# A change to a kernel

A Trainium2 kernel in raw Bass. Each change is traced through the code before it is run; then its result is given, and at the end why.

## The inputs

From the reference program:

~~~python
D_MODEL = 1024
BATCH = 1
SEQ = 256
DEPTH = 2
N_MIXERS = 2
N_HEADS = 16
HEAD_DIM = D_MODEL // N_HEADS
BLOCK_Q = 128
POOL_WINDOWS = (2, 4, 8, 16)
N_POOL_GROUPS = len(POOL_WINDOWS)
POOL_GROUP = D_MODEL // N_POOL_GROUPS
D_FF = 2816
PLE_DIM = 256
EPS = 1e-6
N_MIXERS_2 = 3
HEAD_DIM_2 = 64
N_HEADS_2 = D_MODEL // HEAD_DIM_2
D_FF_2 = 4 * D_MODEL
ROPE_THETA = 10000.0
NORM_EPS = 1e-6
NEG_INF = -1e30
NSA_KV_GROUPS = 4
NSA_CMP_LEN = 32
NSA_CMP_STRIDE = 16
NSA_CMP_HIDDEN = 4 * HEAD_DIM_2
NSA_SEL_LEN = 64
NSA_TOP_N = 16
NSA_WINDOW = 512
NSA_SEL_QBLOCK = 32
NSA_FORCE_BONUS = 1000.0
FOX_QBLOCK = 128
SWA_KV_HEADS = 2
SWA_WINDOW = 128
BAND_QBLOCK = 128
N_LAYERS_A = len(range(0, DEPTH, N_MIXERS_2))
N_LAYERS_B = len(range(1, DEPTH, N_MIXERS_2))
N_LAYERS_C = len(range(2, DEPTH, N_MIXERS_2))
_drawn_inputs = setup_inputs
def setup_inputs(seed=0):
    out = dict(first_inputs(seed))
    for name, value in second_inputs(seed + 1).items():
        if name != "x":
            out[name + "_2"] = value
    return out
def setup_inputs(seed=0):
    import zlib
    import numpy as np
    out = dict(_drawn_inputs(seed))
    spreads = {}
    factors = {'q_norm': 4.208, 'k_norm': 4.619, 'norm_ple': 5.321}
    for name, (base, spread) in spreads.items():
        noise = np.random.default_rng([zlib.crc32(name.encode()), seed]).standard_normal(out[name].shape)
        drawn = base * np.exp(spread * noise) if base else spread * noise
        out[name] = jnp.asarray(drawn.astype(out[name].dtype))
    for name, factor in factors.items():
        out[name] = (out[name] * factor).astype(out[name].dtype)
    return out
~~~

## The kernel

This version passes the check below. Parts that the changes do not touch are left out, as marked.

~~~python
from contextlib import ExitStack
import numpy as np
import concourse.bass as bass
from concourse import mybir
P = 128
TOKENS, DM = 256, 1024
TT = TOKENS // P
KC = DM // P
HEADS, DH = 16, 64
PAIRS = HEADS // 2
SLOT_HEAD = (0, 2, 1, 3)
PAIRED_HALVES = [(0, False), (2, True), (3, True), (1, False), (2, False), (0, True), (3, False), (1, True)]
GROUPS = 4
HG = HEADS // GROUPS
# ... lines 15 to 41 left out
for _name, _n in [("ident", P), ("after_neg", P), ("ones_neg", P), ("ones", P),
                  ("mask", 2 * P), ("cmp_mask", TT * CPAD),
                  ("cmp_valid", TT), ("head_block", HG), ("pick", HEADS)]:
# ... lines 45 to 63 left out
GATES = 5888
# ... lines 65 to 69 left out
NSA_ROUND = [("slc", 0), ("win", 0), ("cmp", None), ("slc", 1), ("win", 1)]
NSA_JOBS = 4 * len(NSA_ROUND)
def nsa_job(n):
    i, thread = divmod(n, 2)
    br, pair = NSA_ROUND[i % len(NSA_ROUND)]
    return thread, 2 * (i // len(NSA_ROUND)) + thread, br, pair
POST = ("nsa", "fox", "mlp")
class Signal:
    def __init__(self, nc, ctx, name, free=0):
        self.sem = ctx.enter_context(nc.semaphore(name))
        self.free = free
        self.seen = {}
    def due(self, who, step=1, turn=None):
        v = self.seen.get(who, 0 if who == "pe" else self.free) + step
        self.seen[who] = v
        if turn is not None:
            v = v + turn.i * turn.each[self]
        return self.sem, v
# ... lines 88 to 90 left out
def network_kernel(nc, stream, x_in, consts_in, cols_in, p_in, count_in, table_in, out):
    f32, f32r = mybir.dt.float32, mybir.dt.float32r
    ALU, ACT, AX = mybir.AluOpType, mybir.ActivationFunctionType, mybir.AxisListType
# ... lines 94 to 102 left out
    with ctx:
# ... lines 104 to 107 left out
        X = sb("X", KC * TOKENS)
# ... lines 109 to 118 left out
        ps = ctx.enter_context(nc.psum_tensor("ps", [P, 8 * 512], f32))
        def bank(b, a=0, n=512):
            return ps[:, b * 512 + a:b * 512 + a + n]
# ... lines 122 to 146 left out
        def two_banks(b):
            return ps[:, b * 512:(b + 2) * 512].rearrange("p (r x) -> p r x", r=2)
# ... lines 149 to 154 left out
        FORGET, PICK = hid_hi[:, 512:512 + TOKENS], hid_hi[:, 768:768 + HEADS]
        HEADS_1 = at(2048, 512)
        def K(name, a=0, n=None):
            o, m = CONST[name]
            return const[:, o + a:o + a + (m - a if n is None else n)]
# ... lines 160 to 162 left out
        def xs(c, n=1):
            return X[:, c * TOKENS:(c + n) * TOKENS]
# ... lines 165 to 185 left out
        ident = K("ident")
# ... lines 187 to 191 left out
        nmax, rsum, coefs = stat[:, 80:96], stat[:, 96:112], stat[:, 112:128]
        cq = stat[:, 128:160]
        def S(name, free=0):
            return Signal(nc, ctx, name, free)
        cols_in_done, const_in, x_in_done = S("cols_in_done"), S("const_in"), [S(f"x_in_done{i}") for i in range(4)]
        piece_in, piece_hi, piece_lo = [S(f"piece_in{k}") for k in range(KC + 4)], S("piece_hi"), S("piece_lo")
        row_in, out_done = S("row_in"), S("out_done")
        raw_in = [S(f"raw_in{r}") for r in range(RAW)]
        hi_done, lo_done, unit_used = S("hi_done"), S("lo_done"), S("unit_used")
        x_ready, normed, squares_ready = S("x_ready"), S("normed"), S("squares_ready")
        copied_act, copied_dve, turned = S("copied_act"), S("copied_dve"), S("turned")
        post_rstd, rows_copied = S("post_rstd"), S("rows_copied")
        squares_added, sums_full = S("squares_added"), S("sums_full")
        var_ready, rstd_ready, rstd_full, rstd_read = S("var_ready"), S("rstd_ready"), S("rstd_full"), S("rstd_read")
        hT_full, hT_hi_done, hT_ready = S("hT_full"), S("hT_hi_done"), S("hT_ready")
        gu_full, scaled, silu_done, second_scaled = S("gu_full"), S("scaled"), S("silu_done"), S("second_scaled")
        rows_ready, rows_turned = S("rows_ready"), S("rows_turned")
        hid_ready, hid_hi_done, hid_split = S("hid_ready"), S("hid_hi_done"), S("hid_split")
        acc_full = S("acc_full")
        proj_full, proj_free = S("proj_full"), [S("proj_free0", 3), S("proj_free1", 3)]
        p_hi_done, p_ready, sg_ready = S("p_hi_done"), S("p_ready"), S("sg_ready")
        u_hi_done, pool_full, pooled = S("u_hi_done"), S("pool_full"), S("pooled")
        sq_ready, ssq_ready, rstdq_ready, qn_ready = S("sq_ready"), S("ssq_ready"), S("rstdq_ready"), S("qn_ready")
        qk_full, tr_act, tr_dve = S("qk_full"), S("tr_act"), S("tr_dve")
# ... lines 216 to 221 stand in the diff
        cos_done, rot_full, rope_done, dup_full, dup_act, taken, nsa_v = (
            S("cos_done"), S("rot_full"), S("rope_done"), S("dup_full"), S("dup_act"), S("taken"), S("nsa_v"))
        gate_exp, gates_turned, hid_exp, masks_ready = S("gate_exp"), S("gates_turned"), S("hid_exp"), S("masks_ready")
        gatesT_ready, hidT_full, hidcV_ready, hid_cmp = S("gatesT_ready"), S("hidT_full"), S("hidcV_ready"), S("hid_cmp")
        gates_ready, win_tmp, win_hi, win_ready = S("gates_ready"), S("win_tmp"), S("win_hi"), S("win_ready")
        hidc_ready, cmp_full, cmp_kv = S("hidc_ready"), S("cmp_full"), S("cmp_kv")
        c_taken, forget_hi, forget_split = S("c_taken"), S("forget_hi"), S("forget_split")
        fl_soft, c_full, c_ready = S("fl_soft"), S("c_full"), S("c_ready")
        qk_taken, v_taken = S("qk_taken"), S("v_taken")
        aside_done = S("aside_done")
        act_step, dve_step, pool_step, odd_done = S("act_step"), S("dve_step"), S("pool_step"), S("odd_done")
        split = {"act": 0, "dve": 0}
        blocks_done = {"pe": 0, "act": 0, "dve": 0}
        def all_of(who, sigs, n):
            for s in sigs:
                s.due(who, n)
        block = ctx.enter_context(nc.Block())
        @block.sync
        def _(sp):
            view = stream.rearrange("(n r) p c -> n r p c", r=RAW)
            def first(r):
                sp.dma_start(raw[:, r * UNIT:(r + 1) * UNIT], view[0, r]).then_inc(raw_in[r].sem, 16)
# ... lines 244 to 266 left out
        def _(pe):
# ... lines 268 to 362 left out
            def spread(b):
                pe.wait_ge(*rstd_ready.due(me))
                for tok in range(TT):
                    mm = nc.tensor.matmul(bank(b, TOKENS + tok * P, P), rstd[:, tok:tok + 1].broadcast_to((P, P)), ident, start=True, stop=True, skip_group_check=True)
                mm.then_inc(rstd_full.sem, 1)
            def sums(s):
# ... lines 369 to 374 left out
                for tok in range(TT):
                    mm = nc.tensor.matmul(bank(7, tok * P, P), at(SQUARES + tok * P, P), K("ones"), start=tok == 0, stop=True, skip_group_check=True)
# ... lines 377 to 491 left out
            def stick(s, u0):
# ... lines 493 to 499 left out
                def scores(g):
# ... lines 501 to 504 left out
                    for s, later in PAIRED_HALVES:
                        h = HG * g + SLOT_HEAD[s]
# ... lines 507 to 515 left out
                def after(g):
# ... lines 517 to 520 left out
                    for b in range(2):
                        nc.tensor.matmul(bank(b), K("after_neg"), nA[:, b * 512:(b + 1) * 512], start=True, stop=False, skip_group_check=True)
                        for s in (2 * b, 2 * b + 1):
                            nc.tensor.matmul(A(0, s, P, P), K("ones_neg"), nB[:, s * P:(s + 1) * P], start=False, stop=True, skip_group_check=True)
                    nc.tensor.matmul(bank(2), K("after_neg"), nB, start=True, stop=True).then_inc(after_full.sem, 1)
# ... lines 526 to 529 left out
                def weighted(g):
# ... lines 531 to 534 left out
                    for pair in range(HG // 2):
                        for tile in range(TT):
                            for j in (2 * pair, 2 * pair + 1):
                                h, s = HG * g + j, SLOT_HEAD[j]
# ... lines 539 to 599 left out
            def fox(s, u0):
# ... lines 601 to 633 left out
                def forget_columns():
                    pe.wait_ge(*c_ready.due(me))
                    for tok in range(TT):
                        mm = nc.tensor.transpose(bank(3, tok * HEADS, HEADS), MINUS_C[0:HEADS, tok * P:(tok + 1) * P], ident[0:HEADS, 0:HEADS])
                    mm.then_inc(c_full.sem, 1)
                def scores(g):
# ... lines 640 to 642 left out
                    for s in range(HG):
                        h = HG * g + SLOT_HEAD[s]
                        pick = PICK[:, h:h + 1].broadcast_to((P, P))
                        nc.tensor.matmul(A(0, s, 0, 256), pick, FORGET, start=s % 2 == 0, stop=False, skip_group_check=True)
                        nc.tensor.matmul(bank(2, s * P, P), pick, FORGET[:, 0:P], start=s == 0, stop=False, skip_group_check=True)
                    for s, first in PAIRED_HALVES:
                        h = HG * g + SLOT_HEAD[s]
# ... lines 650 to 658 left out
                def transposed(g):
                    pe.wait_ge(*pB_ready.due(me))
                    pe.wait_ge(*pA_ready.due(me))
                    for s in range(HG):
# ... lines 663 to 667 left out
                def weighted(g):
# ... lines 669 to 676 left out
                    for pair in range(HG // 2):
                        for tile in range(TT):
                            for j in (2 * pair, 2 * pair + 1):
                                h, s = HG * g + j, SLOT_HEAD[j]
# ... lines 681 to 720 left out
            def group_of(h):
                return h // (2 * HG) * 2 + h % 2
# ... lines 723 to 725 left out
            def nsa(s, u0):
                heads_before = hT_ready.seen[me] + KC
                def q_of(h, a):
                    return arena[rows_of(h), QT + (h // (2 * HG) * HG + h % HG // 2 * 2 + h // HG % 2) * TOKENS + a:][:, 0:P]
                def k_of(br, h, n):
                    return arena[rows_of(h), KT + (0 if br == "slc" else 512) + h // (2 * HG) * TOKENS:][:, 0:n]
                def v_of(br, h, tok):
                    return at(NSA_KV + (0 if br == "slc" else 512) + tok * 256 + group_of(h) * DH, DH)
# ... lines 734 to 789 left out
                def scores(n):
                    thread, g, br, pair = nsa_job(n)
                    a = 2 * thread
                    pe.wait_ge(rope_done.sem, {0: 3, 1: 4, 2: 5, 3: 5, 4: 5, 5: 6, 6: 6}.get(n // 2, 7))
                    if br == "cmp":
                        pe.wait_ge(cmp_kv.sem, 1)
                        for qt in range(TT):
                            for j in range(HG):
                                mm = nc.tensor.matmul(bank(a + j % 2, (qt * 2 + j // 2) * CPAD, CPAD), q_of(HG * g + j, qt * P), cmp_keys(HG * g + j), start=True, stop=True, skip_group_check=True)
# ... lines 799 to 802 left out
                    h = HG * g + 2 * pair
                    for r in range(2):
                        nc.tensor.matmul(bank(a + r, 0, 256), q_of(h + r, P), k_of(br, h + r, 256), start=True, stop=False, skip_group_check=True)
                    for r in range(2):
                        nc.tensor.matmul(bank(a + r, 256, P), q_of(h + r, 0), k_of(br, h + r, P), start=False, stop=False, skip_group_check=True)
                    mask = MASK_M.unsqueeze(1).broadcast_to((P, 2, P))
# ... lines 809 to 811 left out
                def transposed(n):
                    thread, g, br, pair = nsa_job(n)
                    a = 2 * thread
                    eA, eB = exps(n)
                    pe.wait_ge(*pA_ready.due(me))
                    if br == "cmp":
                        for qt in range(TT):
                            mm = nc.tensor.transpose(bank(a, 256 + qt * P, P), eA[:, qt * P:(qt + 1) * P], ident)
                    else:
                        pe.wait_ge(*pB_ready.due(me))
                        for r in range(2):
                            nc.tensor.transpose(bank(a, r * 256, P), eB[:, r * P:(r + 1) * P], ident)
# ... lines 824 to 826 left out
                def weighted(n, then=None):
                    thread, g, br, pair = nsa_job(n)
                    step = 2 * (n // 10) + pair
# ... lines 830 to 833 left out
                    pe.wait_ge(nsa_v.sem, 1 if br == "slc" else 2)
                    if step:
                        pe.wait_ge(hT_ready.sem, heads_before + step)
# ... lines 837 to 840 left out
                    for r in range(2):
                        h = HG * g + 2 * pair + r
                        rows = slice(DH * r, DH * r + DH)
                        nc.tensor.matmul(ps[rows, o:o + TOKENS], v_of(br, h, 0), tA[:, r * 256:(r + 1) * 256], start=br == "slc" and thread == 0, stop=False, skip_group_check=True)
                        nc.tensor.matmul(ps[rows, o + P:o + TOKENS], v_of(br, h, 1), tB[:, r * P:(r + 1) * P], start=False, stop=False, skip_group_check=True)
# ... lines 846 to 911 left out
                pe.wait_ge(gates_ready.sem, 1)
# ... lines 913 to 1002 left out
        def _(act):
# ... lines 1004 to 1015 left out
            def step(ins):
                ins.then_inc(act_step.sem, 1)
                act.wait_ge(*act_step.due(me))
# ... lines 1019 to 1042 left out
            def norm_rows(end, ahead, kind):
                split_to(end + ahead)
                for b in (0, 2, 1, 3):
# ... lines 1046 to 1049 left out
                    nc.scalar.activation(at(SQUARES + b * 512, 512), out_of(kind, b), ACT.Square, accum_out=row_squares[:, b:b + 1]).then_inc(squares_ready.sem, 1)
# ... lines 1051 to 1118 left out
            def stick(s, u0):
# ... lines 1120 to 1131 left out
                def logs(n):
# ... lines 1133 to 1137 left out
                    step(nc.scalar.activation(b, LOGW[n][1], ACT.Abs))
                    nc.scalar.activation(a, a, ACT.Exp, scale=-1.0)
                    step(nc.scalar.activation(b, b, ACT.Exp, scale=-1.0))
                    nc.scalar.activation(a, a, ACT.Ln, bias=1.0)
                    nc.scalar.activation(b, b, ACT.Ln, bias=1.0).then_inc(l_ready.sem, 1)
                def weights(n):
                    act.wait_ge(*warg_ready.due(me))
                    nc.scalar.activation(LOGW[n][0], LOGW[n][0], ACT.Exp)
                    nc.scalar.activation(LOGW[n][1], LOGW[n][1], ACT.Exp).then_inc(w_raw.sem, 1)
# ... lines 1147 to 1190 left out
            def fox(s, u0):
# ... lines 1192 to 1194 left out
                step(nc.scalar.activation(LOG1P, LOGF, ACT.Abs))
                step(nc.scalar.activation(LOG1P, LOG1P, ACT.Exp, scale=-1.0))
                nc.scalar.activation(LOG1P, LOG1P, ACT.Ln, bias=1.0).then_inc(l_ready.sem, 1)
                nc.scalar.activation(PICK, K("pick"), ACT.Copy)
# ... lines 1199 to 1205 left out
                def exponentials():
                    act.wait_ge(*max_ready.due(me))
                    for s in range(HG):
                        for qt in range(TT):
                            e = at(s * 256, 256) if qt else at(1024 + s * P, P)
                            c, to = qt * HG + s, qt * HG + SLOT_HEAD[s]
                            ins = nc.scalar.activation(e, e, ACT.Exp, bias=nmax[:, c:c + 1], accum_out=rsum[:, to:to + 1])
                    ins.then_inc(p_done.sem, 1)
# ... lines 1214 to 1247 left out
                exponentials()
                split_to(u0 + 19)
                copy_transposed()
                heads_high(3)
            def nsa(s, u0):
                def copy_duplicates(kv):
                    for b in range(2):
                        act.wait_ge(*dup_full.due(me))
                        src = bank(4 + b).rearrange("p (g t) -> p g t", g=2)
                        dst = at(NSA_DUP + kv * 1024 + b * 512, 512).rearrange("p (g t) -> p g t", g=2)
                        nc.scalar.activation(dst[0:DH], src[0:DH], ACT.Copy)
                        nc.scalar.activation(dst[DH:P, :, 0:TOKENS - 1], src[DH:P, :, 1:TOKENS], ACT.Copy).then_inc(dup_act.sem, 1)
                def windows_high(kv):
                    if kv:
                        act.wait_ge(unit_used.sem, u0 + 9)
                    else:
                        act.wait_ge(*win_tmp.due(me))
                    nc.scalar.activation(hid_hi[:, 0:NWIN * 16], at(NSA_WIN + kv * 16 * NWIN, NWIN * 16), ACT.Copy).then_inc(win_hi.sem, 1)
                def values(branch, used, b):
                    act.wait_ge(unit_used.sem, used)
                    for tok in range(TT):
                        ins = nc.scalar.activation(at(NSA_KV + branch * 512 + tok * 256, 256), bank(b, tok * 256, 256), ACT.Copy, scale=rstd[:, tok:tok + 1])
# ... lines 1270 to 1283 stand in the diff
                    ins.then_inc(p_done.sem, 1)
                def copy_turned(n):
                    thread, g, br, pair = nsa_job(n)
                    act.wait_ge(*t_full.due(me))
                    if br == "cmp":
                        nc.scalar.activation(cmp_turned(thread), bank(2 * thread, 256, 256), ACT.Copy).then_inc(tA_done.sem, 1)
                    else:
                        nc.scalar.activation(turned_of(n)[0], bank(2 * thread), ACT.Copy).then_inc(tA_done.sem, 1)
                def heads_high(q):
                    act.wait_ge(*hT_full.due(me))
                    if q == 0:
                        act.wait_ge(unit_used.sem, u0 + 15)
                    nc.scalar.activation(pair_of_chunks(hT_hi, q), bank(7).rearrange("p (a t) -> p a t", a=2), ACT.Copy).then_inc(hT_hi_done.sem, 1)
                def hidden_exp(kv):
                    act.wait_ge(unit_used.sem, u0 + 9 + 3 * kv)
                    nc.scalar.activation(HIDC[0:NWIN, kv * CMP_HID:(kv + 1) * CMP_HID], bank(5, 0, CMP_HID)[0:NWIN], ACT.Exp, scale=-1.0).then_inc(hid_exp.sem, 1)
                def hidden_keys():
                    act.wait_ge(*zeros_ready.due(me, 2))
                    act.wait_ge(*hidT_full.due(me))
                    for fc in range(2):
                        ins = nc.scalar.activation(HIDK[:, fc * P:(fc + 1) * P].rearrange("p (g c) -> p g c", g=GROUPS)[:, :, 0:NCMP],
                                                   bank(5, fc * 64, NWIN).rearrange("p (g c) -> p g c", g=GROUPS), ACT.Copy)
                    ins.then_inc(hid_cmp.sem, 1)
                nc.scalar.activation(IDENT_M, ident, ACT.Copy)
                nc.scalar.activation(MASK_M, K("mask", P, P), ACT.Copy).then_inc(masks_ready.sem, 1)
                nc.scalar.preload_act_table(ACT.Exp)
# ... lines 1310 to 1312 left out
                nc.scalar.activation(GATES_T[0:48], GATES_T[0:48], ACT.Exp, scale=-1.0).then_inc(gate_exp.sem, 1)
# ... lines 1314 to 1424 left out
        def _(dve):
# ... lines 1426 to 1435 left out
            def step(ins):
                ins.then_inc(dve_step.sem, 1)
                dve.wait_ge(*dve_step.due(me))
            def piece_low(k):
# ... lines 1440 to 1444 left out
                ins = nc.vector.tensor_tensor(unit_cols(w_lo, r, a * 512, 512), raw[:, r * UNIT + a * 512:r * UNIT + (a + 1) * 512],
# ... lines 1446 to 1451 left out
            def low(s, first, n=2):
                for c in range(first, first + n):
                    dve.wait_ge(*hT_hi_done.due(me))
                    nc.vector.scalar_tensor_tensor(chunk(hT_lo, c), xs(c), C("gains", s * KC + c, 1), f(chunk(hT_hi, c)), ALU.mult, ALU.subtract).then_inc(hT_ready.sem, 1)
            def add_squares(given):
                total = at(SQUARES, 512)
                for b in range(1, 4):
                    dve.wait_ge(squares_ready.sem, given + b + 1)
                    step(nc.vector.tensor_tensor(total, total, at(SQUARES + b * 512, 512), ALU.add))
                nc.vector.tensor_tensor(at(SQUARES, TOKENS), at(SQUARES, TOKENS), at(SQUARES + TOKENS, TOKENS), ALU.add).then_inc(squares_added.sem, 1)
            def mean_square(b):
                dve.wait_ge(*sums_full.due(me))
                nc.vector.tensor_scalar(var, ps[:, b * 512:b * 512 + TT * P:P], 1.0 / DM, EPS, ALU.mult, ALU.add).then_inc(var_ready.sem, 1)
# ... lines 1465 to 1468 left out
            def by_token(n):
                return R.unsqueeze(1).broadcast_to((P, n, TOKENS))
            def chunked(ap):
                return ap.rearrange("p (c t) -> p c t", t=TOKENS)
            def times_rstd(dst, src, scale=None):
                if scale is None:
                    return nc.vector.tensor_tensor(chunked(dst), chunked(src), by_token(2), ALU.mult)
                return nc.vector.scalar_tensor_tensor(chunked(dst), chunked(src), scale, by_token(2), ALU.mult, ALU.mult)
            def ffn(s, u0):
                def one(j, u, t=None):
# ... lines 1479 to 1483 left out
                    for tok in range(TT):
                        dve.wait_ge(*silu_done.due(me, turn=t))
                        ins = nc.vector.scalar_tensor_tensor(at(ACT_AT + tok * 256, 256), bank(b0 + tok, 256, 256), rstd[:, tok:tok + 1],
                                                             sil[:, tok * 256:(tok + 1) * 256], ALU.mult, ALU.mult)
# ... lines 1488 to 1513 left out
            def mlp(s, u0):
                second = at(ACT_AT + 512, 512)
                def one(j, ahead, t=None):
# ... lines 1517 to 1521 left out
                    nc.vector.tensor_tensor(at(ACT_AT, 512), second, second, ALU.mult).then_inc(hid_ready.sem, 1)
# ... lines 1523 to 1545 left out
            def add_to_x(s, kind, end, post):
                more = s + 1 < len(stages)
                if kind in POST:
                    split_to(end + (2 if kind == "nsa" else 3))
                    given = 4 * (s + 1 + post)
                    for tok in range(TT):
                        dve.wait_ge(squares_ready.sem, given + 2 * tok + 1)
                        nc.vector.tensor_copy(rows_of_out(tok), out_bank(tok))
                        step(nc.vector.tensor_scalar(half_var[:, tok:tok + 1], row_squares[:, tok:tok + 1], 1.0 / DM, EPS, ALU.mult, ALU.add))
                        dve.wait_ge(squares_ready.sem, given + 2 * tok + 2)
                        nc.vector.scalar_tensor_tensor(var[:, tok:tok + 1], row_squares[:, tok + 2:tok + 3], 1.0 / DM, half_var[:, tok:tok + 1],
                                                       ALU.mult, ALU.add).then_inc(var_ready.sem, 1)
# ... lines 1558 to 1562 left out
                    nc.vector.tensor_scalar(ROOTS[1], ident, rstd[:, 1:2], None, ALU.mult).then_inc(copied_dve.sem, 1)
                    def add(c):
                        if c % 2 == 0:
                            dve.wait_ge(*turned.due(me))
                        nc.vector.scalar_tensor_tensor(xs(c), turned_bank(c), C("post_gains", post * KC + c, 1), xs(c),
                                                       ALU.mult, ALU.add).then_inc(x_ready.sem, 1)
# ... lines 1569 to 1576 left out
                for b in range(4):
# ... lines 1578 to 1582 left out
                    if kind == "ple":
                        dve.wait_ge(*sg_ready.due(me))
                        step(nc.vector.tensor_tensor(at(b * 512, 512), at(b * 512, 512), acc, ALU.mult))
                        ins = nc.vector.tensor_tensor(xb, xb, at(b * 512, 512), ALU.add)
                    elif kind == "ffn":
                        ins = nc.vector.scalar_tensor_tensor(xb, acc, 0.5, xb, ALU.mult, ALU.add)
                    elif kind == "stick":
                        ins = nc.vector.tensor_tensor(xb, acc, xb, ALU.add)
                    else:
                        for c in (2 * b, 2 * b + 1):
                            ins = nc.vector.scalar_tensor_tensor(xs(c), bank(4 + b, (c % 2) * TOKENS, TOKENS), C("pool_scale", c, 1), xs(c), ALU.mult, ALU.add)
# ... lines 1594 to 1598 left out
            def evacuate(dst, done, parts=1, own=None):
# ... lines 1600 to 1604 left out
                nc.vector.tensor_scalar(dst, src, rstd[:, 1:2], None, ALU.mult).then_inc(proj_free[1].sem, 1)
# ... lines 1606 to 1615 left out
            def stick(s, u0):
                def keys(i, b):
                    for half in range(2):
                        dve.wait_ge(*qk_full.due(me))
                        nc.vector.tensor_scalar(at(i * DM + KT + half * 512, 512), bank(b + half), C("k_gain"), None, ALU.mult).then_inc(tr_dve.sem, 1)
                def head_sums():
                    dve.wait_ge(*sq_ready.due(me))
                    nc.vector.tensor_reduce(ssq, at(ACT_AT, DM).rearrange("p (a d) -> p a d", d=DH), AX.X, ALU.add).then_inc(ssq_ready.sem, 1)
                def normed_heads(off):
                    rows = at(off, DM).rearrange("p (a d) -> p a d", d=DH)
                    dve.wait_ge(*rstdq_ready.due(me))
                    nc.vector.tensor_tensor(rows, rows, rstdq.unsqueeze(2).broadcast_to((P, HEADS, DH)), ALU.mult).then_inc(qn_ready.sem, 1)
                def stay(n):
                    dve.wait_ge(*l_ready.due(me))
                    for nst, z, l in zip(NST[n % 2], LOGW[n], LOGS):
                        ins = nc.vector.scalar_tensor_tensor(nst, z, 0.0, l, ALU.max, ALU.add)
                    ins.then_inc(nst_raw.sem, 1)
                def log_sigmoid(n):
                    dve.wait_ge(*nst_raw.due(me))
                    for z, l in zip(LOGW[n], LOGS):
                        ins = nc.vector.scalar_tensor_tensor(z, z, 0.0, l, ALU.min, ALU.subtract)
# ... lines 1637 to 1687 left out
            def slots(ap):
                return ap.rearrange("p (pair odd) -> p odd pair", odd=2).unsqueeze(3)
            def fox(s, u0):
# ... lines 1691 to 1694 left out
                def masked_scores(g):
                    dve.wait_ge(*s_full.due(me))
                    for s in range(HG):
                        h = HG * g + SLOT_HEAD[s]
                        nc.vector.scalar_tensor_tensor(at(s * 256, 256), A(0, s, 0, 256), cq[:, HEADS + h:HEADS + h + 1], K("mask"), ALU.add, ALU.add)
                        ins = nc.vector.scalar_tensor_tensor(at(1024 + s * P, P), bank(2, s * P, P), cq[:, h:h + 1], K("mask", P, P), ALU.add, ALU.add)
                    step(ins)
                    nc.vector.tensor_reduce(nmax[:, 0:HG], at(1024, 512).rearrange("p (h k) -> p h k", h=HG), AX.X, ALU.max, negate=True)
                    nc.vector.tensor_reduce(nmax[:, HG:2 * HG], at(0, 1024).rearrange("p (h k) -> p h k", h=HG), AX.X, ALU.max, negate=True).then_inc(max_ready.sem, 1)
                def weights():
                    dve.wait_ge(*p_done.due(me))
                    nc.vector.reciprocal(coefs[:, 0:TT * HG], rsum[:, 0:TT * HG]).then_inc(coef_ready.sem, 1)
                    dve.wait_ge(*coef_ready.due(me))
                    A = at(0, 1024).rearrange("p (o a k) -> p o a k", o=2, a=2)
                    nc.vector.tensor_tensor(A, A, slots(coefs[:, HG:2 * HG]).broadcast_to((P, 2, 2, 2 * P)), ALU.mult).then_inc(pA_ready.sem, 1)
# ... lines 1710 to 1719 left out
                step(nc.vector.tensor_tensor(LOGF, bank(0, 0, TOKENS), R, ALU.mult))
# ... lines 1721 to 1723 left out
                step(nc.vector.scalar_tensor_tensor(LOGF, LOGF, 0.0, LOG1P, ALU.min, ALU.subtract))
                nc.vector.tensor_tensor_scan(MINUS_C, K("ones")[:, 0:1].broadcast_to((P, TOKENS)), LOGF, 0.0, ALU.mult, ALU.subtract).then_inc(c_ready.sem, 1)
# ... lines 1726 to 1731 left out
                nc.vector.tensor_scalar(cq, bank(3, 0, 2 * HEADS), -1.0, None, ALU.mult).then_inc(c_taken.sem, 1)
# ... lines 1733 to 1763 left out
            def nsa(s, u0):
                gates = at(GATES, 96).rearrange("p (t h x) -> p t h x", t=TT, x=3)
                cmp_rows = TT * HG
# ... lines 1767 to 1769 left out
                def rope(n, b, dst):
# ... lines 1771 to 1774 left out
                    step(nc.vector.tensor_tensor(x, bank(b).rearrange("p (c t) -> p c t", c=2),
                                                 table("sin").unsqueeze(1).broadcast_to((P, 2, TOKENS)), ALU.mult))
                    nc.vector.tensor_tensor(dst, dst, q, ALU.add).then_inc(rope_done.sem, 1)
                def windows(kv):
                    dve.wait_ge(*dup_act.due(me, 2))
                    hf = CMP_LEN // 2
                    pos = C("cmp_pos", kv * hf, hf).unsqueeze(2).unsqueeze(3).broadcast_to((P, hf, GROUPS, NCMP))
                    src = at(NSA_DUP + kv * 1024, 1024).rearrange("p (g b j) -> p j g b", g=GROUPS, j=CMP_STRIDE)[:, 0:CMP_STRIDE:2]
                    dst = at(NSA_WIN + kv * 16 * NWIN, 16 * NWIN).rearrange("p (j g b) -> p j g b", j=hf, g=GROUPS)
                    q = hf // 2
                    nc.vector.tensor_tensor(dst[:, 0:q], src[:, :, :, 0:NCMP], pos[:, 0:q], ALU.add)
                    nc.vector.tensor_tensor(dst[:, q:hf], src[:, :, :, 1:NCMP + 1], pos[:, q:hf], ALU.add).then_inc(win_tmp.sem, 1)
                def low_windows(kv):
                    dve.wait_ge(*win_hi.due(me))
                    nc.vector.tensor_tensor(hid_lo[:, 0:NWIN * 16], at(NSA_WIN + kv * NWIN * 16, NWIN * 16), f(hid_hi[:, 0:NWIN * 16]), ALU.subtract).then_inc(win_ready.sem, 1)
                def maxima(n):
                    thread, g, br, pair = nsa_job(n)
                    a, c = 2 * thread, 4 * thread
                    dve.wait_ge(*s_full.due(me))
                    if br == "cmp":
                        S = exps(n)[0][:, 0:256]
                        m3 = K("cmp_mask").rearrange("p (t c) -> p t c", t=TT)
                        for qt in range(TT):
                            ins = nc.vector.tensor_tensor(S[:, qt * P:(qt + 1) * P].rearrange("p (r j c) -> p r j c", r=2, j=2),
                                                          two_banks(a)[:, :, qt * 2 * CPAD:(qt + 1) * 2 * CPAD].rearrange("p r (j c) -> p r j c", j=2),
                                                          m3[:, qt:qt + 1, :].unsqueeze(1).broadcast_to((P, 2, 2, CPAD)), ALU.add)
                            if qt == TT - 1:
                                step(ins)
                        m, rows = nmax[:, 8:16], S.rearrange("p (a d) -> p a d", a=cmp_rows)
                        step(nc.vector.tensor_reduce(m, rows, AX.X, ALU.max, negate=True))
                        nc.vector.tensor_tensor(rows, rows, m.unsqueeze(2).broadcast_to((P, cmp_rows, CPAD)), ALU.add).then_inc(max_ready.sem, 1)
                        return
                    nc.vector.tensor_reduce(nmax[:, c:c + 2], two_banks(a)[:, :, 256:384], AX.X, ALU.max, negate=True)
                    nc.vector.tensor_reduce(nmax[:, c + 2:c + 4], two_banks(a)[:, :, 0:256], AX.X, ALU.max, negate=True).then_inc(max_ready.sem, 1)
# ... lines 1809 to 1835 stand in the diff
                    dve.wait_ge(*t_full.due(me))
                    nc.vector.tensor_copy(turned_of(n)[1], bank(2 * nsa_job(n)[0] + 1, 0, 256)).then_inc(tB_done.sem, 1)
                def heads_low(q):
                    dve.wait_ge(*hT_hi_done.due(me))
                    nc.vector.tensor_tensor(pair_of_chunks(hT_lo, q), bank(7).rearrange("p (a t) -> p a t", a=2), f(pair_of_chunks(hT_hi, q)), ALU.subtract).then_inc(hT_ready.sem, 1)
                def gates_down():
                    dve.wait_ge(*gate_exp.due(me))
                    step(nc.vector.tensor_scalar(GATES_T[0:48], GATES_T[0:48], 1.0, None, ALU.add))
                    nc.vector.reciprocal(GATES_T[0:48], GATES_T[0:48]).then_inc(gatesT_ready.sem, 1)
                def hidden(kv):
                    dve.wait_ge(*hid_exp.due(me))
                    e = HIDC[0:NWIN, kv * CMP_HID:(kv + 1) * CMP_HID]
                    step(nc.vector.tensor_scalar(e, e, 1.0, None, ALU.add))
                    step(nc.vector.reciprocal(e, e))
                    nc.vector.tensor_tensor(e, e, bank(5, 0, CMP_HID)[0:NWIN], ALU.mult).then_inc(hidc_ready.sem, 1)
                def hidden_values():
                    dve.wait_ge(*hid_cmp.due(me))
                    dve.wait_ge(*zeros_ready.due(me, 2))
                    for fc in range(2):
                        dst = HIDV[:, fc * 512:(fc + 1) * 512].rearrange("p (g r c) -> p g r c", g=GROUPS, r=HG)
                        ins = nc.vector.tensor_copy(dst[:, :, :, 0:NCMP], bank(5, 128 + fc * 64, NWIN).rearrange("p (g c) -> p g c", g=GROUPS).unsqueeze(2).broadcast_to((P, GROUPS, HG, NCMP)))
                    ins.then_inc(hidcV_ready.sem, 1)
                def compressed():
# ... lines 1859 to 1861 left out
                    for r in range(2):
                        for j in range(2):
                            ins = nc.vector.tensor_scalar(CMP_V.rearrange("p (s t j r d) -> p s t j r d", s=2, t=2, j=2, r=2)[:, :, :, j, r],
                                                          by_group[:, :, r].unsqueeze(2).broadcast_to((P, 2, 2, DH)), K("head_block", 2 * r + j, 1), None, ALU.mult)
                    ins.then_inc(cmp_kv.sem, 1)
                mean_square(7)
                split_to(u0 + 5)
                take_rstd(7)
                take(u0 + 1, 0, QS[0])
                take(u0 + 2, 1, at(NSA_V, 512))
                take(u0 + 3, 2, QS[1])
                split_to(u0 + 6)
                dve.wait_ge(row_in.sem, 64)
                rope(1, 0, at(NSA_K, 512))
                split_to(u0 + 7)
                rope(2, 2, at(KT, 512))
                dve.wait_ge(rope_done.sem, 1)
                take(u0 + 4, 3, QS[0], QSCALE)
                windows(1)
                dve.wait_ge(unit_used.sem, u0 + 5)
                nc.vector.tensor_tensor(GATES_T[0:48], bank(6, 0, TOKENS)[0:48], R[0:48], ALU.mult).then_inc(scaled.sem, 1)
                rope(3, 3, at(QT, 512))
                gates_down()
                split_to(u0 + 8)
# ... lines 1886 to 1891 stand in the diff
                maxima(1)
                weights(0)
                low_windows(0)
                split_to(u0 + 9)
                weights(1)
                rope(4, 7, at(KT + 512, 512))
                split_to(u0 + 10)
                copy_turned(0)
                split_to(u0 + 11)
                maxima(2)
                copy_turned(1)
                low_windows(1)
                weights(2)
                hidden(0)
                split_to(u0 + 12)
                maxima(3)
                copy_turned(2)
                weights(3)
                split_to(u0 + 13)
                copy_turned(3)
                split_to(u0 + 14)
                hidden(1)
                hidden_values()
# ... lines 1915 to 1980 left out
            def pool(s, u0):
# ... lines 1982 to 1984 left out
                for b in range(2):
                    b0 = 2 * (blocks_done[me] % 3)
                    blocks_done[me] += 1
                    for tok in range(TT):
                        dve.wait_ge(*u_hi_done.due(me))
                        nc.vector.scalar_tensor_tensor(pool_u(hid_lo, hT_lo, b, tok, 0, 512), bank(b0 + tok), rstd[:, tok:tok + 1],
                                                       f(pool_u(hid_hi, hT_hi, b, tok, 0, 512)), ALU.mult, ALU.subtract).then_inc(proj_free[tok].sem, 1)
# ... lines 1992 to 1998 left out
                for b in range(4):
# ... lines 2000 to 2003 left out
                    inv = at(7168 + b * TOKENS, TOKENS).unsqueeze(1).broadcast_to((P, 2, TOKENS))
                    nc.vector.tensor_tensor(at(2048 + b * 512, 512).rearrange("p (c t) -> p c t", c=2),
                                            bank(b).rearrange("p (c t) -> p c t", c=2), inv, ALU.mult).then_inc(pooled.sem, 1)
# ... lines 2007 to 2043 left out
        def _(pool):
            me = "pool"
            def step(ins):
                ins.then_inc(pool_step.sem, 1)
                pool.wait_ge(*pool_step.due(me))
            def inverse_rms(sums, tmp, dst, n, width):
                step(nc.gpsimd.tensor_scalar(tmp, sums, 1.0 / width, EPS, ALU.mult, ALU.add))
                return nc.gpsimd.tensor_tensor(dst, tmp, nhalf[:, 0:n], ALU.pow)
            def inverse_rms_of_tokens():
                pool.wait_ge(*var_ready.due(me))
                nc.gpsimd.tensor_tensor(rstd, var, nhalf[:, 0:TT], ALU.pow).then_inc(rstd_ready.sem, 1)
            def add_squares():
                total = at(SQUARES, 512)
                pool.wait_ge(*squares_ready.due(me))
                for b in range(1, 4):
                    pool.wait_ge(*squares_ready.due(me))
                    step(nc.gpsimd.tensor_tensor(total, total, at(SQUARES + b * 512, 512), ALU.add))
                nc.gpsimd.tensor_tensor(at(SQUARES, TOKENS), at(SQUARES, TOKENS), at(SQUARES + TOKENS, TOKENS), ALU.add).then_inc(squares_added.sem, 1)
            def causal_zero(z, heads):
                return nc.gpsimd.affine_select(out=z, in_=z, compare_op=ALU.is_gt, fill=0.0, base=0,
                                               pattern=[[0, heads], [1, P]], channel_multiplier=-1)
            def diagonal_zero(a, b):
                causal_zero(a.rearrange("p (h q) -> p h q", h=HG)[:, :, 0:P], HG)
                return causal_zero(b.rearrange("p (h q) -> p h q", h=HG), HG)
            def nsa():
                pool.dma_start(at(TABLE, NTABLE), table_in).then_inc(row_in.sem, 16)
                pool.wait_ge(row_in.sem, 64)
                def times_cos(n, done, dst):
                    pool.wait_ge(taken.sem, done)
                    nc.gpsimd.tensor_tensor(dst.rearrange("p (c t) -> p c t", c=2), QS[(n - 1) % 2].rearrange("p (c t) -> p c t", c=2),
                                            table("cos").unsqueeze(1).broadcast_to((P, 2, TOKENS)), ALU.mult).then_inc(cos_done.sem, 1)
                def first_tile_weights(n):
# ... lines 2076 to 2082 stand in the diff
                times_cos(2, 3, at(KT, 512))
                times_cos(3, 4, at(QT, 512))
                pool.wait_ge(win_tmp.sem, 1)
                nc.gpsimd.memset(HIDV, 0.0).then_inc(zeros_ready.sem, 1)
                times_cos(4, 5, at(KT + 512, 512))
                for n in range(4):
                    first_tile_weights(n)
                pool.wait_ge(win_ready.sem, 2)
                nc.gpsimd.memset(HIDK, 0.0).then_inc(zeros_ready.sem, 1)
                for i in range(3):
                    times_cos(5 + i, 6 + i, at(QT + 512 + i * 512, 512))
                for n in range(4, NSA_JOBS):
                    first_tile_weights(n)
            def fox_first_tile_weights():
                for _ in range(GROUPS):
                    pool.wait_ge(*coef_ready.due(me))
                    E = at(1024, 512).rearrange("p (o a k) -> p o a k", o=2, a=2)
                    c = coefs[:, 0:HG].rearrange("p (pair odd) -> p odd pair", odd=2)
                    nc.gpsimd.tensor_tensor(E, E, c.unsqueeze(3).broadcast_to((P, 2, 2, P)), ALU.mult).then_inc(pB_ready.sem, 1)
            pool.wait_ge(proj_free[1].sem, 3)
            layer, before = 0, ""
            for (kind, _), nxt in zip(stages, stages[1:] + [("", 0)]):
# ... lines 2105 to 2111 left out
                if kind == "stick":
                    for block in range(4):
                        pool.wait_ge(*ssq_ready.due(me))
                        inverse_rms(ssq, varq, rstdq, HEADS, DH).then_inc(rstdq_ready.sem, 1)
# ... lines 2116 to 2178 left out
def constants():
# ... lines 2180 to 2192 left out
    put("cmp_valid", (t >= CMP_LEN - 1).astype(np.float32).reshape(TT, P).T)
    put("head_block", i[:, None] // CPAD == np.arange(HG)[None, :])
    head = (i < HEADS)[:, None]
    put("pick", (i[:, None] == np.arange(HEADS)[None, :]) | (i[:, None] == 32 + np.arange(HEADS)[None, :]))
# ... lines 2197 to 2209 left out
def small_parameters(v):
# ... lines 2211 to 2223 left out
    put("b_f", np.tile(np.pad(v["fox_b_f_2"][0], (0, 32 - HEADS)), P // 32)[:, None])
    return out
def kernel(**inputs):
# ... lines 2227 to 2241 left out
    q = q.reshape(DM, 2, 2, HG, DH).transpose(0, 1, 3, 2, 4).reshape(DM, DM)
    qs = [q[:, 256 * i:256 * (i + 1)] for i in range(4)]
    head = np.array([4 * (2 * s + r) + 2 * j + t for s in range(2) for t in range(2) for j in range(2) for r in range(2)])
    gates = w[:, 2560:].reshape(DM, HEADS, 3)[:, head].reshape(DM, 3 * HEADS)
    gates = np.concatenate([gates, np.zeros((DM, P - 3 * HEADS), np.float32)], axis=1)
    w1 = v["nsa_cmp_w1_2"][0]
    for part in (kc, vc, ks, qs[0], gates, kw, vs, w1[0], vw, w1[1], qs[1], qs[2], qs[3]):
        units += as_units(chunks(part))
    units += out_units(v["nsa_w_out_2"][0].reshape(HEADS, DH, DM)[head].reshape(DM, DM)) + mlp_units(v["mlp_w_up_2"][0], v["mlp_w_down_2"][0])
    w = v["fox_w_in_2"][0]
    logits = np.concatenate([w[:, 3072:], np.zeros((DM, 32 - HEADS), np.float32)], axis=1)
# ... lines 2253 to 2259 left out
    arrays = {
# ... lines 2261 to 2265 left out
        "counts": np.ascontiguousarray(np.broadcast_to(counts.reshape(1, -1), (P, 4 * TOKENS))),
# ... lines 2267 to 2274 left out
~~~

## The check

Each version is built for the chip and then run in the instruction-level simulator with its race detector on. The run must end, and the outputs must be finite and agree with the reference within bounds. A version can fail by a data race, a semaphore race, a deadlock, NaN or inf, wrong values, a read of memory that it has not written, or a refusal by the build. The simulator fills memory that was never written with NaN and refuses most reads of bytes that still belong to an earlier tile.

## Change 1, to the kernel above

~~~diff
--- before.py
+++ after.py
@@ -216,6 +216,7 @@
         z_full, z_used, l_ready, l_used, nst_raw, nst_ready = S("z_full"), S("z_used"), S("l_ready"), S("l_used"), S("nst_raw"), S("nst_ready")
         after_full, warg_ready, w_raw, w_ready = S("after_full"), S("warg_ready"), S("w_raw"), S("w_ready")
         s_full, s_used, max_ready, p_done = S("s_full"), S("s_used"), S("max_ready"), S("p_done")
+        eB_done, coefB_ready = S("eB_done"), S("coefB_ready")
         t_full, tA_done, tB_done = S("t_full"), S("tA_done"), S("tB_done")
         coef_ready, pA_ready, pB_ready = S("coef_ready"), S("pA_ready"), S("pB_ready")
         zeros_ready = S("zeros_ready")
@@ -1270,14 +1271,16 @@
                     ins.then_inc(nsa_v.sem, 1)
                 def exponentials(n):
                     thread, g, br, pair = nsa_job(n)
-                    act.wait_ge(*max_ready.due(me))
                     eA, eB = exps(n)
                     if br == "cmp":
+                        act.wait_ge(*max_ready.due(me))
                         nc.scalar.activation(eA[:, 0:256], eA[:, 0:256], ACT.Exp).then_inc(p_done.sem, 1)
                         return
                     a, c = 2 * thread, 4 * thread
+                    act.wait_ge(*max_ready.due(me))
                     for r in range(2):
-                        nc.scalar.activation(eB[:, r * P:(r + 1) * P], bank(a + r, 256, P), ACT.Exp, bias=nmax[:, c + r:c + r + 1], accum_out=rsum[:, c + r:c + r + 1])
+                        ins = nc.scalar.activation(eB[:, r * P:(r + 1) * P], bank(a + r, 256, P), ACT.Exp, bias=nmax[:, c + r:c + r + 1], accum_out=rsum[:, c + r:c + r + 1])
+                    ins.then_inc(eB_done.sem, 1)
                     for r in range(2):
                         ins = nc.scalar.activation(eA[:, r * 256:(r + 1) * 256], bank(a + r, 0, 256), ACT.Exp, bias=nmax[:, c + 2 + r:c + 3 + r],
                                                    accum_out=rsum[:, c + 2 + r:c + 3 + r])
@@ -1809,27 +1812,28 @@
                 def weights(n):
                     thread, g, br, pair = nsa_job(n)
                     c = 4 * thread
-                    dve.wait_ge(*p_done.due(me))
                     if n == 0:
-                        dve.wait_ge(gates_ready.sem, 1)
+                        dve.wait_ge(gates_ready.sem, 2)
                     eA, eB = exps(n)
                     if br == "cmp":
+                        dve.wait_ge(*p_done.due(me))
                         rows = eA[:, 0:256].rearrange("p (a d) -> p a d", a=cmp_rows)
                         total, coef = rsum[:, 8:16], coefs[:, 8:16]
-                        c3 = coef.rearrange("p (t h) -> p t h", t=TT)
                         step(nc.vector.tensor_reduce(total, rows, AX.X, ALU.add))
                         step(nc.vector.reciprocal(coef, total))
                         step(nc.vector.tensor_tensor(coef.rearrange("p (t r j) -> p t r j", t=TT, r=2), coef.rearrange("p (t r j) -> p t r j", t=TT, r=2),
                                                      gates[:, :, HG * g:HG * (g + 1), 0].rearrange("p t (j r) -> p t r j", r=2), ALU.mult))
-                        step(nc.vector.tensor_tensor(c3, c3, K("cmp_valid").unsqueeze(2).broadcast_to((P, TT, HG)), ALU.mult))
                         nc.vector.tensor_tensor(rows, rows, coef.unsqueeze(2).broadcast_to((P, cmp_rows, CPAD)), ALU.mult).then_inc(pA_ready.sem, 1)
                         return
                     coef = coefs[:, c:c + 4]
-                    c3 = coef.rearrange("p (t h) -> p t h", t=TT)
                     h = HG * g + 2 * pair
-                    step(nc.vector.reciprocal(coef, rsum[:, c:c + 4]))
-                    nc.vector.tensor_tensor(c3, c3, gates[:, :, h:h + 2, 1 if br == "slc" else 2], ALU.mult).then_inc(coef_ready.sem, 1)
-                    dve.wait_ge(*coef_ready.due(me))
+                    x = 1 if br == "slc" else 2
+                    dve.wait_ge(*eB_done.due(me))
+                    step(nc.vector.reciprocal(coef[:, 0:2], rsum[:, c:c + 2]))
+                    nc.vector.tensor_tensor(coef[:, 0:2], coef[:, 0:2], gates[:, 0, h:h + 2, x], ALU.mult).then_inc(coefB_ready.sem, 1)
+                    dve.wait_ge(*p_done.due(me))
+                    step(nc.vector.reciprocal(coef[:, 2:4], rsum[:, c + 2:c + 4]))
+                    step(nc.vector.tensor_tensor(coef[:, 2:4], coef[:, 2:4], gates[:, 1, h:h + 2, x], ALU.mult))
                     A = eA.rearrange("p (h k) -> p h k", h=2)
                     nc.vector.tensor_tensor(A, A, coef[:, 2:4].unsqueeze(2).broadcast_to((P, 2, 2 * P)), ALU.mult).then_inc(pA_ready.sem, 1)
                 def copy_turned(n):
@@ -1886,6 +1890,8 @@
                 windows(0)
                 dve.wait_ge(*gates_turned.due(me))
                 nc.vector.tensor_copy(at(GATES, 96), bank(6, 256, 96)).then_inc(gates_ready.sem, 1)
+                dve.wait_ge(gates_ready.sem, 1)
+                nc.vector.tensor_tensor(gates[:, :, :, 0], gates[:, :, :, 0], K("cmp_valid").unsqueeze(2).broadcast_to((P, TT, HEADS)), ALU.mult).then_inc(gates_ready.sem, 1)
                 maxima(0)
                 dve.wait_ge(rope_done.sem, 2)
                 take(u0 + 6, 7, QS[1])
@@ -2076,7 +2082,7 @@
                     thread, g, br, pair = nsa_job(n)
                     if br == "cmp":
                         return
-                    pool.wait_ge(*coef_ready.due(me))
+                    pool.wait_ge(*coefB_ready.due(me))
                     B = exps(n)[1].rearrange("p (h k) -> p h k", h=2)
                     nc.gpsimd.tensor_tensor(B, B, coefs[:, 4 * thread:4 * thread + 2].unsqueeze(2).broadcast_to((P, 2, P)), ALU.mult).then_inc(pB_ready.sem, 1)
                 times_cos(1, 1, at(NSA_K, 512))
~~~

### Trace

1. The diff, hunk by hunk.
- Declarations: new semaphores `eB_done` and `coefB_ready`.
- ScalarE `exponentials`: the `max_ready` wait is written once per branch; the second `eB` Exp now increments `eB_done`.
- VectorE `weights`: job 0 waits `gates_ready` 2; the `p_done` wait moves into the branches; the `cmp_valid` step leaves; the coefficients are made in two halves, `coef[:, 0:2]` after `eB_done` and `coef[:, 2:4]` after `p_done`; `coef_ready` leaves.
- VectorE main line: a wait on `gates_ready` 1, then `gates[:, :, :, 0]` times `cmp_valid` in place, incrementing `gates_ready` to 2.
- GpSimd `first_tile_weights`: waits `coefB_ready` instead of `coef_ready`.

2. Counts of the new semaphores. `nsa_job` gives n=0: thread 0, g 0, slc, pair 0; n=1: thread 1, g 1, slc; n=4 and 5: i=2, cmp; n=10: i=5, g 2, slc; n=14 and 15: cmp; n=19: thread 1, g 3, win, pair 1. That leaves 16 jobs that are not cmp.
ScalarE increments `eB_done` once per such job, and `dve.wait_ge(*eB_done.due(me))` asks for 1, 2, up to 16. VectorE increments `coefB_ready` once per such job, and the GpSimd function returns before its wait on cmp jobs, so it also asks for 1 to 16.
Each of the two semaphores has one incrementing engine. `max_ready` and `p_done` are still taken once per job on either path. The counts agree.

3. Does `coef_ready` still count right in the fox stage? Before, nsa incremented it 16 times and both VectorE and GpSimd advanced `seen` by 16. Now none of the three touches it in the printed nsa lines. In fox, `weights` and `fox_first_tile_weights` both start from 1, matching `nc.vector.reciprocal(...).then_inc(coef_ready.sem, 1)`. All parties shift together.

4. Can the new waits form a cycle? ScalarE reaches the `eB_done` increment after the same wait as before and ahead of `p_done`. VectorE waits on `eB_done` where it used to wait on the later `p_done`, and then on `p_done`. GpSimd is released earlier than before. The `gates_ready` 2 wait in `weights(0)` follows the increment in VectorE's own stream. No wait depends on anything later than it did.

5. Does `eB_done` cover both `eB` activations? It sits on r=1 only. The Trainium skill, "PSUM — Partial Sum Buffer", calls the ScalarE queue strict FIFO and says an increment attached to an engine instruction fires when that instruction completes. The increment therefore follows both writes of `eB` and of `rsum[:, c:c + 2]`.
For thread 0 the reciprocal reads columns 0 and 1 of `rsum` while the `eA` activations write accumulators into columns 2 and 3. For thread 1 it is 4 and 5 against 6 and 7. The bytes are disjoint, and none of these VectorE operands is in PSUM.

6. GpSimd now scales `eB` earlier. The chain is Exp into `eB`, `eB_done`, reciprocal, `step`, gate multiply, `coefB_ready`, then `nc.gpsimd.tensor_tensor(B, B, ...)`. It reads `coefs[:, 4 * thread:4 * thread + 2]`, exactly `coef[:, 0:2]`, while VectorE goes on to write `coef[:, 2:4]`, a different pair of columns.
GpSimd may now run while ScalarE writes `eA`. The definition of `exps` is left out. The printed `transposed` reads `eB` and waits on both `pA_ready` and `pB_ready`, and `weights` scales `eA` on VectorE while GpSimd scales `eB`, so the two are used as separate regions.

7. PSUM reuse. `transposed` writes `bank(a, r * 256, P)`, which the `eA` Exp reads. `pB_ready` no longer implies `p_done`. Could the transpose land early? `pe.wait_ge(*pA_ready.due(me))` comes first, and `pA_ready` is incremented after `dve.wait_ge(*p_done.due(me))`. That wait closes it.

8. Overwrites by the next job of the same thread, n+2. `coef[:, 0:2]` is rewritten after `eB_done` of n+2. That follows `max_ready` and `s_full` of n+2, whose scores overwrite banks a and a+1 that hold the transposes of n, and those transposes waited on `pB_ready` of n. The waits of `scores` on the copies are left out; the change does not touch them.
`rsum[:, c:c + 2]` is rewritten by ScalarE after `max_ready` of n+2. In the printed order `weights(0)` precedes `maxima(2)` and `weights(1)` precedes `maxima(3)`, and each reciprocal is closed by `step`.

9. Same-engine hazards in the new `weights`. The reciprocal into `coef[:, 0:2]` is stepped before the multiply. The multiply is not stepped, but the next instruction touches columns 2 and 3 only. Both writes of `coef[:, 2:4]` are stepped before `A` reads it. In the cmp path the gate multiply is still stepped before `rows` reads `coef`.

10. Values. The old `c3` was `[t, h]`, so columns 0:2 met `gates[:, 0, h:h + 2, x]` and columns 2:4 met `gates[:, 1, ...]`. The new indices are the same; for n=19, h = 12 + 2 = 14 and the slice ends at 16. Shapes are [128, 2] on both sides.
For cmp, the validity factor is 0 or 1 per token and tile, so multiplying it into gate column 0 first gives the same product. Only the cmp branch reads column 0 in the printed lines. The broadcast of `K("cmp_valid")` from [128, 2] to [128, 2, 16] matches `gates[:, :, :, 0]`, and 2 x 16 x 3 = 96. All operands are in SBUF on partitions from 0.

11. The new gate multiply. Its input is written by the `tensor_copy` into `at(GATES, 96)`, and `dve.wait_ge(gates_ready.sem, 1)` orders the read after it. Later readers sit behind the wait for 2 in `weights(0)`.

12. TensorE keeps `pe.wait_ge(gates_ready.sem, 1)`, and the semaphore now rises to 2. Can different increments meet that wait? Both come from VectorE, and the second is issued only after VectorE has itself seen the value 1, so the first always meets it.
Does TensorE read the gates after that wait? The lines following it are left out. The printed copy reads `bank(6, 256, 96)`, and the printed uses of `gates` are all on VectorE, so the printed code shows this wait as releasing bank 6. The value 1 still means that the copy is complete. If the wait comes late, the second increment may land around it, but the threshold is already met.

13. Weighing. No printed line shows a race, a miscount, a cycle or a changed value. The riskiest new access is the early GpSimd write of `eB`, closed by `dve.wait_ge(*eB_done.due(me))` ahead of `coefB_ready`. Next comes the in-place write to the gates, closed by `dve.wait_ge(gates_ready.sem, 1)` and the wait for 2. The remaining doubt lies with the second increment of `gates_ready` beside TensorE's wait for 1, and with the reuse chain through unprinted waits. The version is expected to pass.

Verdict before the run: it passes the check (chance of passing: 77 in 100).

### Result

The version passed the check.

## Why change 1 passed

A near version failed with a data race:

~~~text
PsumBankConflict: PSUM bank conflict (core 0): Activation READ(ps) and the earlier DVE READ(ps) both use PSUM bank 0, partitions 0-31, and nothing orders them: the earlier instruction is DVE instruction #532 and engine Activation is only synchronized with DVE instructions through #531.
Prior Instruction I-10375 : DVE TensorReduce out=[dt.float32@stat_set+82:[[160, 128], [1, 2]]] in=[dt.float32@ps_set:[[4096, 128], [512, 2], [1, 256]]] op=AluOpType.max axis=AxisListType.X negate=True  update:S[max_ready]++1
[cut]
~~~

From that version to this one:

~~~diff
--- before.py
+++ after.py
@@ -217,5 +217,5 @@
         after_full, warg_ready, w_raw, w_ready = S("after_full"), S("warg_ready"), S("w_raw"), S("w_ready")
         s_full, s_used, max_ready, p_done = S("s_full"), S("s_used"), S("max_ready"), S("p_done")
-        maxB_ready, eB_done, coefB_ready = S("maxB_ready"), S("eB_done"), S("coefB_ready")
+        eB_done, coefB_ready = S("eB_done"), S("coefB_ready")
         t_full, tA_done, tB_done = S("t_full"), S("tA_done"), S("tB_done")
         coef_ready, pA_ready, pB_ready = S("coef_ready"), S("pA_ready"), S("pB_ready")
@@ -1278,9 +1278,8 @@
                         return
                     a, c = 2 * thread, 4 * thread
-                    act.wait_ge(*maxB_ready.due(me))
+                    act.wait_ge(*max_ready.due(me))
                     for r in range(2):
                         ins = nc.scalar.activation(eB[:, r * P:(r + 1) * P], bank(a + r, 256, P), ACT.Exp, bias=nmax[:, c + r:c + r + 1], accum_out=rsum[:, c + r:c + r + 1])
                     ins.then_inc(eB_done.sem, 1)
-                    act.wait_ge(*max_ready.due(me))
                     for r in range(2):
                         ins = nc.scalar.activation(eA[:, r * 256:(r + 1) * 256], bank(a + r, 0, 256), ACT.Exp, bias=nmax[:, c + 2 + r:c + 3 + r],
@@ -1809,5 +1808,5 @@
                         nc.vector.tensor_tensor(rows, rows, m.unsqueeze(2).broadcast_to((P, cmp_rows, CPAD)), ALU.add).then_inc(max_ready.sem, 1)
                         return
-                    nc.vector.tensor_reduce(nmax[:, c:c + 2], two_banks(a)[:, :, 256:384], AX.X, ALU.max, negate=True).then_inc(maxB_ready.sem, 1)
+                    nc.vector.tensor_reduce(nmax[:, c:c + 2], two_banks(a)[:, :, 256:384], AX.X, ALU.max, negate=True)
                     nc.vector.tensor_reduce(nmax[:, c + 2:c + 4], two_banks(a)[:, :, 0:256], AX.X, ALU.max, negate=True).then_inc(max_ready.sem, 1)
                 def weights(n):
~~~

The version holds because ScalarE's exponentials read a job's PSUM banks only after VectorE's reductions have left them. In `maxima` both reductions read `two_banks(a)`, at columns 256:384 and then 0:256, and only the second carries `.then_inc(max_ready.sem, 1)`. The change splits the work after the exponentials but keeps `act.wait_ge(*max_ready.due(me))` ahead of the first `eB` Exp, which reads `bank(a + r, 256, P)`.

The near version put `maxB_ready` on the first reduction and started the `eB` Exp from it, while the second reduction could still be reading. The message names that reduction: I-10375 writes `stat_set+82`, which is `nmax[:, 2:4]` (80 + 0 + 2, thread 0), reads 256 columns in each of two banks and updates `max_ready`. ScalarE was synchronized through #531 only, likely the first reduction. The Activation is not named; it is likely the r=0 Exp on bank 0.

The columns are disjoint and both accesses are reads. The rule comes from the Trainium skill, "PSUM — Partial Sum Buffer": two engines in one bank and quadrant at once collide, reads against reads and disjoint columns included. The message agrees. The new early releases, `eB_done` and `coefB_ready`, free only SBUF work on `rsum`, `coefs`, `gates` and `eB`, and the transposes into the banks still wait on `pA_ready`.

The trace in hindsight. The forecast was right. Steps 5 to 7 decided it: the early releases lead to SBUF operands only, and `pA_ready` holds the transposes back. One sentence is false as written: step 4's "No wait depends on anything later than it did", since the wait in `weights(0)` went from `gates_ready` 1 to the later increment 2. It does no harm, because both increments precede that wait in VectorE's own stream. Step 4 noted that the Exp keeps "the same wait as before", but only as a deadlock check; no step tested that wait as the guard against ScalarE and VectorE reading one bank together, the risk the near version shows. Steps 6, 8 and 12 rested on left-out lines: `exps`, the waits of `scores`, and what TensorE does after `pe.wait_ge(gates_ready.sem, 1)`. The result settles those doubts, and the second `gates_ready` increment, for the simulator; a chip run is not run.

To carry over. When a wait is split so that one engine starts earlier on part of a PSUM tile, check whether another engine still reads or writes any column of the same bank and quadrant. While another engine still reads or writes that bank and quadrant, an earlier release is safe from bank collision only where the released instructions touch SBUF or another bank or quadrant.
